# Both mixer output projections moved onto the seven-product wide path, with combination tiles made in the mixer stages and work-pool tags shared

A Trainium2 kernel in Tile, reviewed for correctness before it was run.

## The reference

~~~python
import jax, jax.numpy as jnp
from jax import lax
import numpy as np
D_MODEL = 2048
BATCH = 1
SEQ = 256
DEPTH = 2
CONV_WIDTH = D_MODEL // 2
CONV_GROUPS = 8
CONV_K = 3
SGU_WIDTH = D_MODEL // 2
SGU_GROUPS = 8
SGU_GROUP_DIM = SGU_WIDTH // SGU_GROUPS
SGU_CHUNK = 128
MIX_IN_WIDTH = 3 * CONV_WIDTH + 2 * SGU_WIDTH
N_HEADS = 16
HEAD_DIM = D_MODEL // N_HEADS
MOBA_BLOCK = 256
MOBA_TOPK = 3
Q_CHUNK = 32
D_FF = 4 * D_MODEL
N_EVEN = (DEPTH + 1) // 2
N_ODD = DEPTH // 2
EPS = 1e-6
kernel_name = "hybrid_conv_sgu_moba_block"
def rms_norm(x, g):
    xf = x.astype(jnp.float32)
    y = xf * lax.rsqrt(jnp.mean(xf * xf, axis=-1, keepdims=True) + EPS)
    return (y * g.astype(jnp.float32)).astype(x.dtype)
def alibi_slopes():
    return 2.0 ** (-8.0 * jnp.arange(1, N_HEADS + 1, dtype=jnp.float32) / N_HEADS)
def conv_sgu_mixer(h, w_in, conv_w, sgu_gain, w_s, b_s, w_out):
    B_, S, _ = h.shape
    z = h @ w_in
    gate_b, gate_c, xa, u, v = jnp.split(
        z, [CONV_WIDTH, 2 * CONV_WIDTH, 3 * CONV_WIDTH, 3 * CONV_WIDTH + SGU_WIDTH], axis=-1)
    y = gate_c * xa
    yp = jnp.pad(y, ((0, 0), (CONV_K - 1, 0), (0, 0)))
    conv = yp[:, 0:S, :] * conv_w[:, 0]
    for tap in range(1, CONV_K):
        conv = conv + yp[:, tap:tap + S, :] * conv_w[:, tap]
    a_out = gate_b * conv
    u = jax.nn.gelu(u)
    v = jax.nn.gelu(v).reshape(B_, S // SGU_CHUNK, SGU_CHUNK, SGU_GROUPS, SGU_GROUP_DIM)
    v = rms_norm(v, sgu_gain.reshape(SGU_GROUPS, SGU_GROUP_DIM))
    causal = jnp.tril(jnp.ones((SGU_CHUNK, SGU_CHUNK), dtype=bool))
    w_causal = jnp.where(causal[None], w_s, jnp.zeros_like(w_s))
    mixed = jnp.einsum('gij,bcjgd->bcigd', w_causal, v) + b_s.T[None, None, :, :, None]
    b_out = u * mixed.reshape(B_, S, SGU_WIDTH)
    return jnp.concatenate([a_out, b_out], axis=-1) @ w_out
def moba_attention(q, k, v):
    B_, H, S, hd = q.shape
    s_pad = -(-S // MOBA_BLOCK) * MOBA_BLOCK
    pad = ((0, 0), (0, 0), (0, s_pad - S), (0, 0))
    q, k, v = jnp.pad(q, pad), jnp.pad(k, pad), jnp.pad(v, pad)
    nb = s_pad // MOBA_BLOCK
    topk = min(MOBA_TOPK, nb)
    k_blocks = k.reshape(B_, H, nb, MOBA_BLOCK, hd)
    v_blocks = v.reshape(B_, H, nb, MOBA_BLOCK, hd)
    k_mean = jnp.mean(k_blocks.astype(jnp.float32), axis=3)
    scale = HEAD_DIM ** -0.5
    slopes = alibi_slopes()
    b_ix = jnp.arange(B_)[:, None, None, None]
    h_ix = jnp.arange(H)[None, :, None, None]
    blk_off = jnp.arange(MOBA_BLOCK)
    def chunk(c):
        q0 = c * Q_CHUNK
        qc = lax.dynamic_slice_in_dim(q, q0, Q_CHUNK, axis=2)
        t = q0 + jnp.arange(Q_CHUNK)
        own = q0 // MOBA_BLOCK
        gate = jnp.einsum('bhqd,bhnd->bhqn', qc.astype(jnp.float32), k_mean)
        gate = jnp.where(jnp.arange(nb) < own, gate, -jnp.inf)
        _, idx = lax.top_k(gate, topk)
        valid = jnp.arange(topk) < own
        kg = k_blocks[b_ix, h_ix, idx]
        vg = v_blocks[b_ix, h_ix, idx]
        kpos = idx[..., None] * MOBA_BLOCK + blk_off
        dist_sel = (t[None, None, :, None, None] - kpos).astype(jnp.float32)
        s_sel = (jnp.einsum('bhqd,bhqjkd->bhqjk', qc, kg).astype(jnp.float32) * scale
                 - slopes[None, :, None, None, None] * dist_sel)
        s_sel = jnp.where(valid[:, None], s_sel, -jnp.inf).reshape(B_, H, Q_CHUNK, topk * MOBA_BLOCK)
        k_own = lax.dynamic_index_in_dim(k_blocks, own, axis=2, keepdims=False)
        v_own = lax.dynamic_index_in_dim(v_blocks, own, axis=2, keepdims=False)
        own_pos = own * MOBA_BLOCK + blk_off
        dist_own = (t[:, None] - own_pos[None, :]).astype(jnp.float32)
        s_own = (jnp.einsum('bhqd,bhkd->bhqk', qc, k_own).astype(jnp.float32) * scale
                 - slopes[None, :, None, None] * dist_own)
        s_own = jnp.where(own_pos[None, :] <= t[:, None], s_own, -jnp.inf)
        p = jax.nn.softmax(jnp.concatenate([s_sel, s_own], axis=-1), axis=-1)
        p_sel = p[..., :topk * MOBA_BLOCK].reshape(B_, H, Q_CHUNK, topk, MOBA_BLOCK).astype(v.dtype)
        p_own = p[..., topk * MOBA_BLOCK:].astype(v.dtype)
        return (jnp.einsum('bhqjk,bhqjkd->bhqd', p_sel, vg)
                + jnp.einsum('bhqk,bhkd->bhqd', p_own, v_own))
    outs = lax.map(chunk, jnp.arange(s_pad // Q_CHUNK))
    out = outs.transpose(1, 0, 3, 2, 4).reshape(B_, s_pad, H * hd)
    return out[:, :S]
def moba_mixer(h, w_qkv, q_gain, k_gain, w_o):
    B_, S, _ = h.shape
    qkv = (h @ w_qkv).reshape(B_, S, 3, N_HEADS, HEAD_DIM)
    q = rms_norm(qkv[:, :, 0], q_gain).transpose(0, 2, 1, 3)
    k = rms_norm(qkv[:, :, 1], k_gain).transpose(0, 2, 1, 3)
    v = qkv[:, :, 2].transpose(0, 2, 1, 3)
    return moba_attention(q, k, v) @ w_o
def channel_mlp(h, w_up, w_down):
    a = jax.nn.relu(h @ w_up)
    return (a * a) @ w_down
def setup_inputs(seed: int = 0) -> dict:
    key = jax.random.key(seed)
    ks = jax.random.split(key, 16)
    f32 = jnp.float32
    nrm = lambda k, shape, fan_in: jax.random.normal(k, shape, f32) * (fan_in ** -0.5)
    gain = lambda k, shape: 1.0 + 0.02 * jax.random.normal(k, shape, f32)
    return {
        "x": jax.random.normal(ks[0], (BATCH, SEQ, D_MODEL), f32),
        "mix_norm": gain(ks[1], (DEPTH, D_MODEL)),
        "ffn_norm": gain(ks[2], (DEPTH, D_MODEL)),
        "w_in": nrm(ks[3], (N_EVEN, D_MODEL, MIX_IN_WIDTH), D_MODEL),
        "conv_w": nrm(ks[4], (N_EVEN, CONV_WIDTH, CONV_K), CONV_K),
        "sgu_gain": gain(ks[5], (N_EVEN, SGU_WIDTH)),
        "w_s": nrm(ks[6], (N_EVEN, SGU_GROUPS, SGU_CHUNK, SGU_CHUNK), SGU_CHUNK),
        "b_s": 1.0 + 0.02 * jax.random.normal(ks[7], (N_EVEN, SGU_GROUPS, SGU_CHUNK), f32),
        "w_mix_out": nrm(ks[8], (N_EVEN, D_MODEL, D_MODEL), D_MODEL),
        "w_qkv": nrm(ks[9], (N_ODD, D_MODEL, 3 * D_MODEL), D_MODEL),
        "q_gain": gain(ks[10], (N_ODD, HEAD_DIM)),
        "k_gain": gain(ks[11], (N_ODD, HEAD_DIM)),
        "w_attn_out": nrm(ks[12], (N_ODD, D_MODEL, D_MODEL), D_MODEL),
        "w_up": nrm(ks[13], (DEPTH, D_MODEL, D_FF), D_MODEL),
        "w_down": nrm(ks[14], (DEPTH, D_FF, D_MODEL), D_FF),
    }
def reference(x, mix_norm, ffn_norm, w_in, conv_w, sgu_gain, w_s, b_s, w_mix_out,
              w_qkv, q_gain, k_gain, w_attn_out, w_up, w_down):
    for layer in range(DEPTH):
        i = layer // 2
        h = rms_norm(x, mix_norm[layer])
        if layer % 2 == 0:
            x = x + conv_sgu_mixer(h, w_in[i], conv_w[i], sgu_gain[i], w_s[i], b_s[i], w_mix_out[i])
        else:
            x = x + moba_mixer(h, w_qkv[i], q_gain[i], k_gain[i], w_attn_out[i])
        h = rms_norm(x, ffn_norm[layer])
        x = x + channel_mlp(h, w_up[layer], w_down[layer])
    return x
_drawn_inputs = setup_inputs
def setup_inputs(seed=0):
    import zlib
    import numpy as np
    out = dict(_drawn_inputs(seed))
    spreads = {}
    factors = {'ffn_norm': 2.723, 'sgu_gain': 8.0, 'b_s': 7.413, 'q_gain': 8.0, 'k_gain': 8.0}
    for name, (base, spread) in spreads.items():
        noise = np.random.default_rng([zlib.crc32(name.encode()), seed]).standard_normal(out[name].shape)
        drawn = base * np.exp(spread * noise) if base else spread * noise
        out[name] = __import__('jax').numpy.asarray(drawn.astype(out[name].dtype))
    for name, factor in factors.items():
        out[name] = (out[name] * factor).astype(out[name].dtype)
    return out
~~~

## The kernel before

This version passed the check below.

~~~python
import math
from contextlib import ExitStack
import concourse.bass as bass
import concourse.tile as tile
from concourse import mybir
from concourse.masks import make_identity
from concourse._compat import with_exitstack
F32 = mybir.dt.float32
F32R = mybir.dt.float32r
I32 = mybir.dt.int32
AF = mybir.ActivationFunctionType
ALU = mybir.AluOpType
AX = mybir.AxisListType
P = 128
T = 256
NT = T // P
D = 2048
NB = 512
G = NB // P
NJ = D // NB
HEADS = 16
EPS = 1e-6
MASKED = -1e30
C_MIXG, C_FFNG, C_BS, C_CONV, C_QG, C_KG, C_END = 0, 32, 64, 72, 96, 97, 98
@with_exitstack
def trunk_kernel(ctx: ExitStack, tc, x, xT, vecs, sgu_gain, wsT, w_in, w_mix, w_qkv, w_ao, w_up, w_dn, out):
    nc = tc.nc
    pool = lambda name, bufs=1, **kw: ctx.enter_context(tc.tile_pool(name=name, bufs=bufs, **kw))
    const = pool("const")
    raws = pool("raws", 3)
    parts = pool("parts", 6)
    acts = pool("acts", 4)
    small = pool("small", 4)
    psum = pool("psum", 4, space=bass.MemoryType.PSUM)
    scope = ctx.enter_context(ExitStack())
    def stage(name):
        scope.close()
        return scope.enter_context(tc.tile_pool(name=name, bufs=2))
    work = stage("mix0")
    idle = lambda: None
    pending = []
    def load_chunk(src, first=False):
        raw = first_raw if first else raws.tile([P, G, NB], F32, name="raw")
        if not first:
            nc.sync.dma_start(raw, src)
        got = []
        for h in range(2):
            hi = parts.tile([P, 2, NB], F32R, name="whi")
            lo = parts.tile([P, 2, NB], F32R, name="wlo")
            for a, b in ((0, 1), (1, 2)) if first else ((0, 2),):
                w = raw[:, 2 * h + a:2 * h + b]
                nc.scalar.activation(hi[:, a:b], w, AF.Copy)
                nc.vector.tensor_tensor(lo[:, a:b], w, hi[:, a:b].bitcast(F32), ALU.subtract)
            got += [(hi[:, 0], lo[:, 0]), (hi[:, 1], lo[:, 1])]
        return got
    def unit(acts_t, src, order=(0, 1, 2, 3), first=False, last=False, behind=()):
        ps = [psum.tile([P, NB], F32, name=f"acc{t}", tag="acc") for t in range(NT)]
        for n, c in enumerate(order):
            if callable(acts_t[c]):
                acts_t[c] = acts_t[c]()
            chunk = load_chunk(src[c], first and n == 0)
            for later in behind[n:n + 1]:
                later()
            if n >= 1 and pending:
                pending.pop(0)()
            ahi, alo = parts_of(acts_t[c])
            if last and n == G - 1:
                steps = [(k, t, term) for t in range(NT) for k in range(G) for term in range(3)]
            else:
                steps = [(k, t, term) for k in range(G) for term in range(3) for t in range(NT)]
            for k, t, term in steps:
                hi, lo = chunk[k]
                held, streamed = ((ahi, hi), (ahi, lo), (alo, hi))[term]
                start = n == 0 and k == 0 and term == 0
                stop = n == G - 1 and k == G - 1 and term == 2
                nc.tensor.matmul(ps[t], held[:, k, t * P:(t + 1) * P], streamed, start=start, stop=stop)
        return ps
    def unit_t(acts_t, src, behind=()):
        ps = [psum.tile([P, 2, T], F32, name=f"up{f}", tag="acc" if f < 2 else "tp") for f in range(G)]
        for c in range(G):
            chunk = load_chunk(src[c])
            for later in behind[c:c + 1]:
                later()
            if c >= 1 and pending:
                pending.pop(0)()
            both = acts_t[c]
            for k, (hi, lo) in enumerate(chunk):
                start, stop = c == 0 and k == 0, c == G - 1 and k == G - 1
                for f in range(G):
                    nc.tensor.matmul(ps[f], hi[:, f * P:(f + 1) * P], both[:, k], start=start, stop=False,
                                     skip_group_check=True)
                for f in range(G):
                    nc.tensor.matmul(ps[f][:, 0], lo[:, f * P:(f + 1) * P], both[:, k, 0], start=False, stop=stop,
                                     skip_group_check=True)
        return ps
    def combine(src):
        a11, a21, a12, a22 = src[:, 0, :P], src[:, 0, P:], src[:, 1, :P], src[:, 1, P:]
        s = work.tile([P, 4, P], F32, name="comb", tag="comb", bufs=1)
        nc.vector.tensor_tensor(s[:, 0], a21, a22, ALU.subtract)
        nc.vector.tensor_tensor(s[:, 2], a21, a11, ALU.subtract)
        nc.vector.tensor_tensor(s[:, 1], a11, s[:, 0], ALU.subtract)
        nc.vector.tensor_tensor(s[:, 3], a12, s[:, 1], ALU.subtract)
        both = work.tile([P, 2, 4, P], F32R, name="combs", tag="combs", bufs=4)
        nc.scalar.activation(both[:, 0], s, AF.Copy)
        nc.vector.tensor_tensor(both[:, 1], s, both[:, 0].bitcast(F32), ALU.subtract)
        return both
    def split_weights(w):
        n = w.shape[1]
        hi = parts.tile([P, 2, NB], F32R, name="whi")
        lo = parts.tile([P, 2, NB], F32R, name="wlo")
        nc.scalar.activation(hi[:, :n], w, AF.Copy)
        nc.vector.tensor_tensor(lo[:, :n], w, hi[:, :n].bitcast(F32), ALU.subtract)
        return hi, lo
    SUMS, DRAIN = (0, 2, 4), 6
    def wide(pairs, combs, src, x_of, fresh=False, last=False):
        C = [[psum.tile([P, NB], F32, name=f"c{t}{q}", tag="acc") for q in range(2)] for t in range(NT)]
        mixed = None
        for t in range(NT):
            for q in range(2):
                nc.scalar.activation(C[t][q], x_of(t, q), AF.Copy)
        def product(ps, held, streamed, start, stop):
            for term in range(3):
                h, m = ((0, 0), (0, 1), (1, 0))[term]
                nc.tensor.matmul(ps, held[h], streamed[m], start=start and term == 0, stop=stop and term == 2,
                                 skip_group_check=True)
        for n in range(8):
            raw = raws.tile([P, 2, 2, NB], F32, name="raw")
            for q in range(2):
                nc.sync.dma_start(raw[:, q], src[q][n // 2][:, 2 * (n % 2):2 * (n % 2) + 2])
            pair, i = pairs[n]
            a = lambda k, t: tuple(pair[:, 2 * i + k, m, t * P:(t + 1) * P] for m in range(2))
            cut = lambda both, q: tuple(w[:, q] for w in both)
            if n in SUMS:
                first, stop = n == SUMS[0], n == SUMS[-1]
                s = lambda m: tuple(combs[n][:, h, m] for h in range(2))
                left, right = raw[:, 0], raw[:, 1]
                b11 = split_weights(left[:, 0:1])
                b2 = split_weights(raw[:, :, 1])
                nc.vector.tensor_tensor(left[:, 0], left[:, 0], right[:, 0], ALU.add)
                nc.vector.tensor_tensor(right[:, 0], right[:, 0], right[:, 1], ALU.add)
                nc.vector.tensor_tensor(right[:, 1], left[:, 0], right[:, 1], ALU.add)
                nc.vector.tensor_tensor(left[:, 1], right[:, 1], left[:, 1], ALU.add)
                t13 = split_weights(raw[:, :, 0])
                t42 = split_weights(raw[:, :, 1])
                if first:
                    mixed = {m: psum.tile([P, NB], F32, name=f"p{m}", tag="tp") for m in (1, 5, 7, 6)}
                order = (1, 5, 2, 3, 7, 6, 4) if first and fresh else (1, 5, 7, 6, 2, 3, 4)
                for m in order:
                    held, streamed = {
                        1: (a(0, 0), cut(b11, 0)), 2: (a(1, 0), cut(b2, 0)), 3: (s(3), cut(b2, 1)),
                        4: (a(1, 1), cut(t42, 0)), 5: (s(0), cut(t13, 0)), 6: (s(1), cut(t42, 1)),
                        7: (s(2), cut(t13, 1))}[m]
                    if m in mixed:
                        product(mixed[m], held, streamed, first, stop)
                    else:
                        product({2: C[0][0], 3: C[0][1], 4: C[1][0]}[m], held, streamed, False, False)
            else:
                both = [split_weights(raw[:, :, k]) for k in range(2)]
                if n == DRAIN:
                    s1, u2, u3, w3 = (work.tile([P, NB], F32, name=x, tag=x, bufs=1) for x in ("s1", "u2", "u3", "w3"))
                    nc.scalar.activation(s1, mixed[1], AF.Copy)
                    nc.vector.tensor_tensor(u2, mixed[6], s1, ALU.subtract)
                    nc.vector.tensor_tensor(u3, mixed[7], u2, ALU.add)
                    nc.vector.tensor_tensor(u2, mixed[5], u2, ALU.add)
                    nc.vector.tensor_tensor(w3, mixed[5], u3, ALU.add)
                if n >= DRAIN and pending:
                    pending.pop(0)()
                quadrants = [(t, q) for t in range(NT) for q in range(2)]
                if n == 7:
                    steps = [(t, q, k) for t, q in quadrants for k in range(2)]
                else:
                    steps = [(t, q, k) for k in range(2) for t, q in quadrants]
                for t, q, k in steps:
                    product(C[t][q], a(k, t), cut(both[k], q), False, n == 7 and k == 1)
        for t, q, part, op in ((0, 0, s1, ALU.add), (0, 1, u2, ALU.add), (1, 0, u3, ALU.subtract), (1, 1, w3, ALU.add)):
            w = NB // 2 if last and t and q else NB
            for b in range(0, NB, w):
                xb = x_of(t, q)[:, b:b + w]
                nc.vector.tensor_tensor(xb, C[t][q][:, b:b + w], part[:, b:b + w], op)
                if last is not False:
                    last(t, q, b, xb)
    def act_pair(tag):
        return acts.tile([P, G, 2, T], F32R, name=tag, tag=tag, bufs=4 if tag == "h" else 5)
    def parts_of(pair):
        return pair[:, :, 0], pair[:, :, 1]
    def split(pair, at, src):
        hi, lo = parts_of(pair)
        nc.scalar.activation(hi[at], src, AF.Copy)
        nc.vector.tensor_tensor(lo[at], src, hi[at].bitcast(F32), ALU.subtract)
    def split_scaled(pair, k, src, scale):
        hi, lo = parts_of(pair)
        nc.scalar.activation(hi[:, k], src, AF.Copy, scale=scale)
        nc.vector.scalar_tensor_tensor(lo[:, k], src, scale, hi[:, k].bitcast(F32), ALU.mult, ALU.subtract)
    def tps():
        return psum.tile([P, NB], F32, name="tp", tag="tp")
    def rsqrt_(v, n, name):
        y = small.tile([P, n], F32, name=name)
        a = small.tile([P, n], F32, name=name + "a")
        h = small.tile([P, n], I32, name=name + "i")
        nc.vector.tensor_scalar(h, v.bitcast(I32), 1, None, ALU.logical_shift_right)
        nc.vector.tensor_scalar(y.bitcast(I32), h, -1.0, float(0x5F3759DF), ALU.mult, ALU.add)
        nc.vector.tensor_scalar(v, v, -0.5, None, ALU.mult)
        for _ in range(3):
            nc.vector.tensor_tensor(a, y, y, ALU.mult)
            nc.vector.tensor_tensor(a, a, v, ALU.mult)
            nc.vector.scalar_tensor_tensor(y, a, 1.5, y, ALU.add, ALU.mult)
        return y
    first_raw = raws.tile([P, G, NB], F32, name="raw")
    vec = const.tile([P, C_END], F32, name="vec")
    warm = small.tile([P, 1], F32, name="warm")
    nc.vector.memset(warm, 0.0)
    nc.scalar.activation(warm, warm, AF.Copy)
    nc.scalar.dma_start(vec, vecs)
    ident = const.tile([P, P], F32, name="ident")
    make_identity(nc, ident)
    ones = const.tile([P, P], F32, name="ones")
    nc.vector.memset(ones, 1.0)
    x_sb = [const.tile([P, D], F32, name=f"x{t}") for t in range(NT)]
    wsT_sb = work.tile([P, 8, P], F32, name="wsT_sb", tag="B", bufs=1)
    sg = work.tile([P, 1024], F32, name="sg", tag="A", bufs=1)
    def load_x(j):
        for t in range(NT):
            cols = slice(j * NB, (j + 1) * NB)
            nc.sync.dma_start(x_sb[t][:, cols], x[t * P:(t + 1) * P, cols])
    def load_sgu():
        nc.sync.dma_start(wsT_sb, wsT)
        nc.sync.dma_start(sg, bass.AP(tensor=sgu_gain.tensor, offset=sgu_gain.offset, ap=[[0, P], [1, 1024]]))
        nc.gpsimd.affine_select(out=wsT_sb, in_=wsT_sb, pattern=[[0, 8], [1, P]], compare_op=ALU.is_ge,
                                fill=0.0, base=0, channel_multiplier=-1)
    def stats(ss, j):
        for t in range(NT):
            junk = work.tile([P, NB], F32, name="junk")
            xb = x_sb[t][:, j * NB:(j + 1) * NB]
            nc.vector.scalar_tensor_tensor(junk, xb, 1.0, xb, ALU.mult, ALU.mult, accum_out=ss[:, t, j:j + 1])
    def rstd_of(ss):
        v = small.tile([P, NT], F32, name="var")
        nc.vector.tensor_reduce(v, ss, AX.X, ALU.add)
        nc.vector.tensor_scalar(v, v, 1.0 / D, EPS, ALU.mult, ALU.add)
        return rsqrt_(v, NT, "rstd")
    def norm_block(hT, j, ss, gcol):
        stats(ss, j)
        pending.append(lambda: turn_block(hT, j, gcol))
    def turn_block(hT, j, gcol):
        pair = act_pair("h")
        for half in range(2):
            tp = tps()
            for i in range(2):
                for t in range(NT):
                    c = j * NB + (2 * half + i) * P
                    nc.tensor.transpose(tp[:, i * T + t * P:i * T + (t + 1) * P], x_sb[t][:, c:c + P], ident)
            for i in range(2):
                k = 2 * half + i
                g = gcol + j * G + k
                split_scaled(pair, k, tp[:, i * T:(i + 1) * T], vec[:, g:g + 1])
        hT[j] = pair
    def transposed(src):
        tiles = []
        for half in range(2):
            tp = tps()
            for i in range(2):
                for t in range(NT):
                    c = (2 * half + i) * P
                    nc.tensor.transpose(tp[:, i * T + t * P:i * T + (t + 1) * P], src[t][:, c:c + P], ident)
            tiles.append(tp)
        return tiles
    def split_transposed(src):
        pair = act_pair("a")
        for half, tp in enumerate(transposed(src)):
            split(pair, (slice(None), slice(2 * half, 2 * half + 2)), tp.rearrange("p (k t) -> p k t", k=2))
        return pair
    def scaled(ps, rstd, name, func=AF.Copy, bufs=2):
        got = []
        both = work.tile([P, NT, NB], F32, name=name, tag=name, bufs=bufs)
        for t in range(NT):
            s = both[:, t]
            nc.scalar.activation(s, ps[t], func, scale=rstd[:, t:t + 1])
            got.append(s)
        return got
    def new_ss():
        return small.tile([P, NT, NJ], F32, name="ss")
    def first_block(j):
        xt = acts.tile([P, G, T], F32, name="xt", tag="a", bufs=5)
        if j == 0:
            for k in range(G):
                nc.sync.dma_start(xt[:, k], xT[:, k])
                if k == 0:
                    nc.sync.dma_start(first_raw[:, 0], w_in[2][0][:, 0])
            for k in range(1, G):
                nc.sync.dma_start(first_raw[:, k], w_in[2][0][:, k])
        else:
            nc.sync.dma_start(xt, xT[:, j * G:(j + 1) * G])
        pair = act_pair("h")
        for k in range(G):
            g = C_MIXG + j * G + k
            split_scaled(pair, k, xt[:, k], vec[:, g:g + 1])
        return pair
    hT = [lambda j=j: first_block(j) for j in range(NJ)]
    mixed_in = [None] * 4
    tail = ()
    for half in range(2):
        ps_c = unit(hT, w_in[2 + half], first=half == 0, behind=tail)
        ps_x = unit(hT, w_in[4 + half], behind=[lambda j=j: load_x(j) for j in range(NJ)] if half == 0 else ())
        if half == 0:
            load_sgu()
            ss = new_ss()
            for j in range(NJ):
                stats(ss, j)
            rstd = rstd_of(ss)
        gc = scaled(ps_c, rstd, "gc")
        for t in range(NT):
            nc.vector.scalar_tensor_tensor(gc[t], ps_x[t], rstd[:, t:t + 1], gc[t], ALU.mult, ALU.mult)
        yp = work.tile([P, G, T + 2], F32, name="yp", tag="C", bufs=1)
        conv = work.tile([P, G, T], F32, name="conv", tag="E", bufs=1)
        nc.gpsimd.memset(yp[:, :, 0:2], 0.0)
        def convolve():
            for h2, tp in enumerate(transposed(gc)):
                nc.scalar.activation(yp[:, 2 * h2:2 * h2 + 2, 2:], tp.rearrange("p (k t) -> p k t", k=2), AF.Copy)
            for k in range(G):
                cw = C_CONV + 3 * (half * G + k)
                nc.vector.tensor_scalar(conv[:, k], yp[:, k, 0:T], vec[:, cw:cw + 1], None, ALU.mult)
                for tap in (1, 2):
                    nc.vector.scalar_tensor_tensor(conv[:, k], yp[:, k, tap:tap + T], vec[:, cw + tap:cw + tap + 1],
                                                   conv[:, k], ALU.mult, ALU.add)
        gb = scaled(unit(hT, w_in[half], behind=(idle, convolve)), rstd, "gc")
        def gate():
            for h2, tp in enumerate(transposed(gb)):
                at = conv[:, 2 * h2:2 * h2 + 2]
                nc.vector.tensor_tensor(at, tp.rearrange("p (k t) -> p k t", k=2), at, ALU.mult)
            mixed_in[half] = act_pair("a")
            split(mixed_in[half], (slice(None),), conv)
        v = scaled(unit(hT, w_in[8 + half], behind=(idle, gate)), rstd, "F", AF.Gelu_apprx_tanh, bufs=1)
        v2 = small.tile([P, NT, G], F32, name="v2")
        for t in range(NT):
            junk = work.tile([P, NB], F32, name="junk")
            nc.vector.tensor_tensor(junk, v[t], v[t], ALU.mult)
            nc.vector.tensor_reduce(v2[:, t], junk.rearrange("p (g d) -> p g d", g=G), AX.X, ALU.add)
        v2 = v2.rearrange("p t g -> p (t g)")
        nc.vector.tensor_scalar(v2, v2, 1.0 / P, EPS, ALU.mult, ALU.add)
        rv = rsqrt_(v2, NT * G, "rv")
        for t in range(NT):
            for k in range(G):
                g = half * G + k
                cols = slice(k * P, (k + 1) * P)
                nc.vector.scalar_tensor_tensor(v[t][:, cols], v[t][:, cols], rv[:, t * G + k:t * G + k + 1],
                                               sg[:, g * P:(g + 1) * P], ALU.mult, ALU.mult)
        mix = work.tile([P, NT, NB], F32, name="mix", bufs=1)
        def mix_tokens():
            for t in range(NT):
                m = tps()
                for k in range(G):
                    cols = slice(k * P, (k + 1) * P)
                    nc.tensor.matmul(m[:, cols], wsT_sb[:, half * G + k], v[t][:, cols], start=True, stop=True)
                for k in range(G):
                    b = C_BS + half * G + k
                    cols = slice(k * P, (k + 1) * P)
                    nc.vector.tensor_scalar(mix[:, t, cols], m[:, cols], vec[:, b:b + 1], None, ALU.add)
        u = scaled(unit(hT, w_in[6 + half], behind=(idle, idle, mix_tokens)), rstd, "gc", AF.Gelu_apprx_tanh)
        for t in range(NT):
            nc.vector.tensor_tensor(u[t], u[t], mix[:, t], ALU.mult)
        def turn(half=half, u=u):
            mixed_in[2 + half] = split_transposed(u)
        tail = (idle, turn)
    def project(acts_t, w, order, gcol, behind=()):
        ss = new_ss()
        hT = [None] * NJ
        for j in range(NJ):
            ps = unit(acts_t, w[j], order, behind=behind if j == 0 else ())
            for t in range(NT):
                xb = x_sb[t][:, j * NB:(j + 1) * NB]
                nc.vector.tensor_tensor(xb, ps[t], xb, ALU.add)
            norm_block(hT, j, ss, gcol)
        return hT, rstd_of(ss)
    def mlp(layer, hT, rstd, gcol):
        aT, combs = {}, {}
        rows = work.tile([P, T], F32, name="rows", bufs=1)
        def spread():
            tp = tps()
            for t in range(NT):
                held = work.tile([P, P], F32, name="held", bufs=1)
                nc.vector.tensor_scalar(held, ones, rstd[:, t:t + 1], None, ALU.mult)
                nc.tensor.matmul(tp[:, t * P:(t + 1) * P], held, ident, start=True, stop=True)
            nc.scalar.activation(rows, tp[:, :T], AF.Copy)
        def up(j):
            pair = act_pair("a")
            got = unit_t(hT, w_up[layer, j], (idle, idle, spread) if j == 0 else ())
            for half in range(2):
                r = work.tile([P, 2, T], F32, name="r")
                for f in range(2):
                    ps = got[2 * half + f]
                    nc.scalar.activation(r[:, f], ps[:, 1], AF.Copy)
                    nc.vector.tensor_tensor(r[:, f], ps[:, 0], r[:, f], ALU.add)
                nc.vector.scalar_tensor_tensor(r, r, 0.0, rows.unsqueeze(1).broadcast_to([P, 2, T]), ALU.max, ALU.mult)
                nc.scalar.activation(r, r, AF.Square)
                split(pair, (slice(None), slice(2 * half, 2 * half + 2)), r)
                if 2 * (j % 4) + half in SUMS:
                    combs[2 * j + half] = combine(r)
            aT[j] = pair
        ss = new_ss()
        nxt = [None] * NJ
        done = 0
        for s in range(4):
            while done < min(16, 4 * s + 5):
                up(done)
                done += 1
            for jw in range(2):
                cols = lambda q: slice((2 * jw + q) * NB, (2 * jw + q + 1) * NB)
                def leave(t, q, b, xb):
                    at = (2 * jw + q) * NB + b
                    nc.sync.dma_start(out[t * P:(t + 1) * P, at:at + xb.shape[-1]], xb)
                wide([(aT[4 * s + n // 2], n % 2) for n in range(8)], {n: combs[8 * s + n] for n in SUMS},
                     [w_dn[layer, s, 2 * jw + q] for q in range(2)], lambda t, q: x_sb[t][:, cols(q)], fresh=jw == 0,
                     last=leave if s == 3 and gcol is None else False)
                if s == 3 and gcol is not None:
                    for q in range(2):
                        norm_block(nxt, 2 * jw + q, ss, gcol)
        return (nxt, rstd_of(ss)) if gcol is not None else None
    hT, rstd = project(mixed_in, w_mix, (0, 2, 1, 3), C_FFNG, tail)
    work = stage("mlp0")
    hT, rstd = mlp(0, hT, rstd, C_MIXG + 16)
    work = stage("mix1")
    scale = P ** -0.5
    SEG = ((0, P), (P, P + T))
    dist = const.tile([P, P + T], F32, name="dist")
    for t, (a, b) in enumerate(SEG):
        nc.gpsimd.iota(dist[:, a:b], pattern=[[1, b - a]], base=-t * P, channel_multiplier=-1,
                       allow_small_or_imprecise_dtypes=True)
        nc.gpsimd.affine_select(out=dist[:, a:b], in_=dist[:, a:b], pattern=[[-1, b - a]], compare_op=ALU.is_ge,
                                fill=MASKED, base=t * P, channel_multiplier=1)
    def head_norm(ps, rstd, gain, tag):
        q = scaled(ps, rstd, "gc")
        q2 = small.tile([P, NT, G], F32, name="v2")
        for t in range(NT):
            junk = work.tile([P, NB], F32, name="junk")
            nc.vector.tensor_tensor(junk, q[t], q[t], ALU.mult)
            nc.vector.tensor_reduce(q2[:, t], junk.rearrange("p (g d) -> p g d", g=G), AX.X, ALU.add)
        q2 = q2.rearrange("p t g -> p (t g)")
        nc.vector.tensor_scalar(q2, q2, 1.0 / P, EPS, ALU.mult, ALU.add)
        rq = rsqrt_(q2, NT * G, "rv")
        for t in range(NT):
            for k in range(G):
                cols = slice(k * P, (k + 1) * P)
                nc.vector.tensor_scalar(q[t][:, cols], q[t][:, cols], rq[:, t * G + k:t * G + k + 1], None, ALU.mult)
        def flip():
            qT = work.tile([P, G, T], F32, name="qT", tag=tag, bufs=1)
            for half, tp in enumerate(transposed(q)):
                nc.scalar.activation(qT[:, 2 * half:2 * half + 2], tp.rearrange("p (k t) -> p k t", k=2), AF.Copy,
                                     scale=gain)
            return qT
        return flip
    def scores(hg, qT, kT):
        s = work.tile([P, G, P + T], F32, name="s", tag="A", bufs=1)
        mx = small.tile([P, NT, G], F32, name="mx")
        sm = small.tile([P, NT, G], F32, name="sm")
        for k in range(G):
            slope = 2.0 ** (-8.0 * (hg * G + k + 1) / HEADS)
            tp = tps()
            for t, (a, b) in enumerate(SEG):
                nc.tensor.matmul(tp[:, a:b], qT[:, k, t * P:(t + 1) * P], kT[:, k, 0:b - a], start=True, stop=True)
            nc.vector.scalar_tensor_tensor(s[:, k], dist, slope / scale, tp[:, :P + T], ALU.mult, ALU.add)
        for t, (a, b) in enumerate(SEG):
            nc.vector.tensor_reduce(mx[:, t], s[:, :, a:b], AX.X, ALU.max)
        nc.vector.tensor_scalar(mx, mx, -scale, None, ALU.mult)
        for k in range(G):
            for t, (a, b) in enumerate(SEG):
                nc.scalar.activation(s[:, k, a:b], s[:, k, a:b], AF.Exp, bias=mx[:, t, k:k + 1], scale=scale,
                                     accum_out=sm[:, t, k:k + 1])
        nc.vector.reciprocal(sm, sm)
        for k in range(G):
            for t, (a, b) in enumerate(SEG):
                nc.vector.tensor_scalar(s[:, k, a:b], s[:, k, a:b], sm[:, t, k:k + 1], None, ALU.mult)
        return s
    def attend(s, v):
        def turn(k):
            tp = tps()
            for n, a in enumerate((0, P, 2 * P)):
                nc.tensor.transpose(tp[:, n * P:(n + 1) * P], s[:, k, a:a + P], ident)
            pT = work.tile([P, T + P], F32, name="pT")
            nc.scalar.activation(pT, tp[:, :T + P], AF.Copy)
            return pT
        pair = act_pair("a")
        pTs = [turn(0), turn(1)]
        for half in range(2):
            po = tps()
            for i in range(2):
                k = 2 * half + i
                pT = pTs[k]
                cols = slice(k * P, (k + 1) * P)
                nc.tensor.matmul(po[:, i * T:(i + 1) * T], v[0][:, cols], pT[:, 0:T], start=True, stop=False)
                nc.tensor.matmul(po[:, i * T + P:(i + 1) * T], v[1][:, cols], pT[:, T:T + P], start=False, stop=True)
                if half == 0:
                    pTs.append(turn(k + 2))
            split(pair, (slice(None), slice(2 * half, 2 * half + 2)), po.rearrange("p (k t) -> p k t", k=2))
        return pair
    oT = [None] * 4
    tail = [idle] * G
    for hg in range(4):
        got = {}
        def flip_q():
            got["qT"] = flip()
        def flip_k():
            got["kT"] = flip()
        def softmax():
            got["s"] = scores(hg, got["qT"], got["kT"])
        flip = head_norm(unit(hT, w_qkv[hg], behind=tail), rstd, vec[:, C_QG:C_QG + 1], "B")
        flip = head_norm(unit(hT, w_qkv[4 + hg], behind=(idle, idle, flip_q)), rstd, vec[:, C_KG:C_KG + 1], "C")
        v = scaled(unit(hT, w_qkv[8 + hg], behind=(idle, idle, flip_k, softmax)), rstd, "E", bufs=1)
        def put(hg=hg, got=got, v=v):
            oT[hg] = attend(got["s"], v)
        tail = (idle, put)
    hT, rstd = project(oT, w_ao, (0, 1, 2, 3), C_FFNG + 16, tail)
    work = stage("mlp1")
    mlp(1, hT, rstd, None)
def kernel(**inputs):
    import numpy as np
    import concourse.bacc as bacc
    from concourse.bass_utils import run_bass_kernel_spmd as run
    a = {k: np.asarray(v) for k, v in inputs.items()}
    def blocks(w):
        k, n = w.shape
        w = w.reshape(k // D, 4, G, P, n // NB, NB).transpose(0, 4, 1, 3, 2, 5)
        return np.ascontiguousarray(w)
    x = a["x"].reshape(T, D)
    rows = lambda v, n: v.reshape(n, P).T
    vecs = np.concatenate([
        rows(a["mix_norm"], 32), rows(a["ffn_norm"], 32), a["b_s"][0].T,
        a["conv_w"][0].reshape(8, P, 3).transpose(1, 0, 2).reshape(P, 24),
        rows(a["q_gain"], 1), rows(a["k_gain"], 1)], axis=1)
    laid = {
        "x": x,
        "xT": x.T.reshape(D // P, P, T).transpose(1, 0, 2),
        "vecs": vecs,
        "sgu_gain": a["sgu_gain"],
        "wsT": a["w_s"][0].transpose(2, 0, 1),
        "w_in": blocks(a["w_in"][0])[0],
        "w_mix": blocks(a["w_mix_out"][0])[0],
        "w_qkv": blocks(a["w_qkv"][0])[0],
        "w_ao": blocks(a["w_attn_out"][0])[0],
        "w_up": np.stack([blocks(w)[0] for w in a["w_up"]]),
        "w_dn": np.stack([blocks(w) for w in a["w_down"]]),
    }
    nc = bacc.Bacc("TRN2", target_bir_lowering=False, num_devices=1)
    arrays, args = {}, []
    for name, v in laid.items():
        v = np.ascontiguousarray(v)
        arrays[f"in_{name}"] = v
        args.append(nc.dram_tensor(f"in_{name}", v.shape, mybir.dt.from_np(v.dtype), kind="ExternalInput").ap())
    args.append(nc.dram_tensor("out_dram", (T, D), F32, kind="ExternalOutput").ap())
    with tile.TileContext(nc) as tc:
        trunk_kernel(tc, *args)
    r = run(nc, [arrays], core_ids=[0])
    return r.results[0]["out_dram"].reshape(1, T, D)
~~~

## The change

`project` used to run plain three-term matmuls through `unit`. It now uses `wide`, so three of its eight contraction steps use seven products instead of eight, as the MLP down projection already does. The operand sums are prepared early, in `gate` for the first layer and in `attend` for the second, and looked up by step. To hold the extra tiles, `comb` and `o` share the `junk` slots and the four drain temporaries move into two `gc` tiles. The row statistics move from VectorE to ScalarE.

~~~diff
--- before.py
+++ after.py
@@ -94,9 +94,9 @@
                                      skip_group_check=True)
         return ps
     def combine(src):
         a11, a21, a12, a22 = src[:, 0, :P], src[:, 0, P:], src[:, 1, :P], src[:, 1, P:]
-        s = work.tile([P, 4, P], F32, name="comb", tag="comb", bufs=1)
+        s = work.tile([P, 4, P], F32, name="comb", tag="junk")
         nc.vector.tensor_tensor(s[:, 0], a21, a22, ALU.subtract)
         nc.vector.tensor_tensor(s[:, 2], a21, a11, ALU.subtract)
         nc.vector.tensor_tensor(s[:, 1], a11, s[:, 0], ALU.subtract)
         nc.vector.tensor_tensor(s[:, 3], a12, s[:, 1], ALU.subtract)
@@ -110,10 +110,9 @@
         lo = parts.tile([P, 2, NB], F32R, name="wlo")
         nc.scalar.activation(hi[:, :n], w, AF.Copy)
         nc.vector.tensor_tensor(lo[:, :n], w, hi[:, :n].bitcast(F32), ALU.subtract)
         return hi, lo
-    SUMS, DRAIN = (0, 2, 4), 6
-    def wide(pairs, combs, src, x_of, fresh=False, last=False):
+    def wide(steps, src, x_of, sums=(0, 2, 4), fresh=False, last=False, behind=()):
         C = [[psum.tile([P, NB], F32, name=f"c{t}{q}", tag="acc") for q in range(2)] for t in range(NT)]
         mixed = None
         for t in range(NT):
             for q in range(2):
@@ -122,18 +121,20 @@
             for term in range(3):
                 h, m = ((0, 0), (0, 1), (1, 0))[term]
                 nc.tensor.matmul(ps, held[h], streamed[m], start=start and term == 0, stop=stop and term == 2,
                                  skip_group_check=True)
-        for n in range(8):
+        for n, (at, pair, i, comb) in enumerate(steps):
             raw = raws.tile([P, 2, 2, NB], F32, name="raw")
             for q in range(2):
-                nc.sync.dma_start(raw[:, q], src[q][n // 2][:, 2 * (n % 2):2 * (n % 2) + 2])
-            pair, i = pairs[n]
+                nc.sync.dma_start(raw[:, q], src[q][at // 2][:, 2 * (at % 2):2 * (at % 2) + 2])
+            for later in behind[n:n + 1]:
+                later()
+            pair, comb = pair(), comb()
             a = lambda k, t: tuple(pair[:, 2 * i + k, m, t * P:(t + 1) * P] for m in range(2))
             cut = lambda both, q: tuple(w[:, q] for w in both)
-            if n in SUMS:
-                first, stop = n == SUMS[0], n == SUMS[-1]
-                s = lambda m: tuple(combs[n][:, h, m] for h in range(2))
+            if n in sums:
+                first, stop = n == sums[0], n == sums[-1]
+                s = lambda m: tuple(comb[:, h, m] for h in range(2))
                 left, right = raw[:, 0], raw[:, 1]
                 b11 = split_weights(left[:, 0:1])
                 b2 = split_weights(raw[:, :, 1])
                 nc.vector.tensor_tensor(left[:, 0], left[:, 0], right[:, 0], ALU.add)
@@ -155,23 +156,24 @@
                     else:
                         product({2: C[0][0], 3: C[0][1], 4: C[1][0]}[m], held, streamed, False, False)
             else:
                 both = [split_weights(raw[:, :, k]) for k in range(2)]
-                if n == DRAIN:
-                    s1, u2, u3, w3 = (work.tile([P, NB], F32, name=x, tag=x, bufs=1) for x in ("s1", "u2", "u3", "w3"))
+                if n == 6:
+                    s1, u2, u3, w3 = (y[:, i] for y in [work.tile([P, 2, NB], F32, name="gc") for _ in range(2)]
+                                      for i in range(2))
                     nc.scalar.activation(s1, mixed[1], AF.Copy)
                     nc.vector.tensor_tensor(u2, mixed[6], s1, ALU.subtract)
                     nc.vector.tensor_tensor(u3, mixed[7], u2, ALU.add)
                     nc.vector.tensor_tensor(u2, mixed[5], u2, ALU.add)
                     nc.vector.tensor_tensor(w3, mixed[5], u3, ALU.add)
-                if n >= DRAIN and pending:
+                if n >= 6 and pending:
                     pending.pop(0)()
                 quadrants = [(t, q) for t in range(NT) for q in range(2)]
                 if n == 7:
-                    steps = [(t, q, k) for t, q in quadrants for k in range(2)]
+                    turns = [(t, q, k) for t, q in quadrants for k in range(2)]
                 else:
-                    steps = [(t, q, k) for k in range(2) for t, q in quadrants]
-                for t, q, k in steps:
+                    turns = [(t, q, k) for k in range(2) for t, q in quadrants]
+                for t, q, k in turns:
                     product(C[t][q], a(k, t), cut(both[k], q), False, n == 7 and k == 1)
         for t, q, part, op in ((0, 0, s1, ALU.add), (0, 1, u2, ALU.add), (1, 0, u3, ALU.subtract), (1, 1, w3, ALU.add)):
             w = NB // 2 if last and t and q else NB
             for b in range(0, NB, w):
@@ -230,9 +232,9 @@
     def stats(ss, j):
         for t in range(NT):
             junk = work.tile([P, NB], F32, name="junk")
             xb = x_sb[t][:, j * NB:(j + 1) * NB]
-            nc.vector.scalar_tensor_tensor(junk, xb, 1.0, xb, ALU.mult, ALU.mult, accum_out=ss[:, t, j:j + 1])
+            nc.scalar.activation(junk, xb, AF.Square, accum_out=ss[:, t, j:j + 1])
     def rstd_of(ss):
         v = small.tile([P, NT], F32, name="var")
         nc.vector.tensor_reduce(v, ss, AX.X, ALU.add)
         nc.vector.tensor_scalar(v, v, 1.0 / D, EPS, ALU.mult, ALU.add)
@@ -295,8 +297,9 @@
             split_scaled(pair, k, xt[:, k], vec[:, g:g + 1])
         return pair
     hT = [lambda j=j: first_block(j) for j in range(NJ)]
     mixed_in = [None] * 4
+    sums_in = {}
     tail = ()
     for half in range(2):
         ps_c = unit(hT, w_in[2 + half], first=half == 0, behind=tail)
         ps_x = unit(hT, w_in[4 + half], behind=[lambda j=j: load_x(j) for j in range(NJ)] if half == 0 else ())
@@ -327,8 +330,10 @@
                 at = conv[:, 2 * h2:2 * h2 + 2]
                 nc.vector.tensor_tensor(at, tp.rearrange("p (k t) -> p k t", k=2), at, ALU.mult)
             mixed_in[half] = act_pair("a")
             split(mixed_in[half], (slice(None),), conv)
+            for i in range(2 - half):
+                sums_in[4 * half + i] = combine(conv[:, 2 * i:2 * i + 2])
         v = scaled(unit(hT, w_in[8 + half], behind=(idle, gate)), rstd, "F", AF.Gelu_apprx_tanh, bufs=1)
         v2 = small.tile([P, NT, G], F32, name="v2")
         for t in range(NT):
             junk = work.tile([P, NB], F32, name="junk")
@@ -359,17 +364,18 @@
             nc.vector.tensor_tensor(u[t], u[t], mix[:, t], ALU.mult)
         def turn(half=half, u=u):
             mixed_in[2 + half] = split_transposed(u)
         tail = (idle, turn)
-    def project(acts_t, w, order, gcol, behind=()):
+    def project(acts_t, combs, w, order, gcol, behind):
         ss = new_ss()
         hT = [None] * NJ
-        for j in range(NJ):
-            ps = unit(acts_t, w[j], order, behind=behind if j == 0 else ())
-            for t in range(NT):
-                xb = x_sb[t][:, j * NB:(j + 1) * NB]
-                nc.vector.tensor_tensor(xb, ps[t], xb, ALU.add)
-            norm_block(hT, j, ss, gcol)
+        for jw in range(2):
+            steps = [(at, lambda c=at // 2: acts_t[c], at % 2, lambda at=at: combs.get(at)) for at in order[jw]]
+            wide(steps, [w[2 * jw + q] for q in range(2)],
+                 lambda t, q: x_sb[t][:, (2 * jw + q) * NB:(2 * jw + q + 1) * NB],
+                 sums=(0, 2, 4) if jw else (1, 3, 5), fresh=jw == 0, behind=() if jw else behind)
+            for q in range(2):
+                norm_block(hT, 2 * jw + q, ss, gcol)
         return hT, rstd_of(ss)
     def mlp(layer, hT, rstd, gcol):
         aT, combs = {}, {}
         rows = work.tile([P, T], F32, name="rows", bufs=1)
@@ -391,9 +397,9 @@
                     nc.vector.tensor_tensor(r[:, f], ps[:, 0], r[:, f], ALU.add)
                 nc.vector.scalar_tensor_tensor(r, r, 0.0, rows.unsqueeze(1).broadcast_to([P, 2, T]), ALU.max, ALU.mult)
                 nc.scalar.activation(r, r, AF.Square)
                 split(pair, (slice(None), slice(2 * half, 2 * half + 2)), r)
-                if 2 * (j % 4) + half in SUMS:
+                if 2 * (j % 4) + half in (0, 2, 4):
                     combs[2 * j + half] = combine(r)
             aT[j] = pair
         ss = new_ss()
         nxt = [None] * NJ
@@ -406,16 +412,16 @@
                 cols = lambda q: slice((2 * jw + q) * NB, (2 * jw + q + 1) * NB)
                 def leave(t, q, b, xb):
                     at = (2 * jw + q) * NB + b
                     nc.sync.dma_start(out[t * P:(t + 1) * P, at:at + xb.shape[-1]], xb)
-                wide([(aT[4 * s + n // 2], n % 2) for n in range(8)], {n: combs[8 * s + n] for n in SUMS},
+                wide([(n, lambda n=n: aT[4 * s + n // 2], n % 2, lambda n=n: combs.get(8 * s + n)) for n in range(8)],
                      [w_dn[layer, s, 2 * jw + q] for q in range(2)], lambda t, q: x_sb[t][:, cols(q)], fresh=jw == 0,
                      last=leave if s == 3 and gcol is None else False)
                 if s == 3 and gcol is not None:
                     for q in range(2):
                         norm_block(nxt, 2 * jw + q, ss, gcol)
         return (nxt, rstd_of(ss)) if gcol is not None else None
-    hT, rstd = project(mixed_in, w_mix, (0, 2, 1, 3), C_FFNG, tail)
+    hT, rstd = project(mixed_in, sums_in, w_mix, ((5, 0, 2, 1, 3, 4, 6, 7), (0, 2, 1, 3, 4, 5, 6, 7)), C_FFNG, tail)
     work = stage("mlp0")
     hT, rstd = mlp(0, hT, rstd, C_MIXG + 16)
     work = stage("mix1")
     scale = P ** -0.5
@@ -468,9 +474,9 @@
         for k in range(G):
             for t, (a, b) in enumerate(SEG):
                 nc.vector.tensor_scalar(s[:, k, a:b], s[:, k, a:b], sm[:, t, k:k + 1], None, ALU.mult)
         return s
-    def attend(s, v):
+    def attend(s, v, hg):
         def turn(k):
             tp = tps()
             for n, a in enumerate((0, P, 2 * P)):
                 nc.tensor.transpose(tp[:, n * P:(n + 1) * P], s[:, k, a:a + P], ident)
@@ -488,11 +494,16 @@
                 nc.tensor.matmul(po[:, i * T:(i + 1) * T], v[0][:, cols], pT[:, 0:T], start=True, stop=False)
                 nc.tensor.matmul(po[:, i * T + P:(i + 1) * T], v[1][:, cols], pT[:, T:T + P], start=False, stop=True)
                 if half == 0:
                     pTs.append(turn(k + 2))
-            split(pair, (slice(None), slice(2 * half, 2 * half + 2)), po.rearrange("p (k t) -> p k t", k=2))
+            o = work.tile([P, 2, T], F32, name="o", tag="junk")
+            nc.scalar.activation(o, po.rearrange("p (k t) -> p k t", k=2), AF.Copy)
+            split(pair, (slice(None), slice(2 * half, 2 * half + 2)), o)
+            if half == 0 and hg < 3:
+                sums_o[2 * hg] = combine(o)
         return pair
     oT = [None] * 4
+    sums_o = {}
     tail = [idle] * G
     for hg in range(4):
         got = {}
         def flip_q():
@@ -504,11 +515,11 @@
         flip = head_norm(unit(hT, w_qkv[hg], behind=tail), rstd, vec[:, C_QG:C_QG + 1], "B")
         flip = head_norm(unit(hT, w_qkv[4 + hg], behind=(idle, idle, flip_q)), rstd, vec[:, C_KG:C_KG + 1], "C")
         v = scaled(unit(hT, w_qkv[8 + hg], behind=(idle, idle, flip_k, softmax)), rstd, "E", bufs=1)
         def put(hg=hg, got=got, v=v):
-            oT[hg] = attend(got["s"], v)
+            oT[hg] = attend(got["s"], v, hg)
         tail = (idle, put)
-    hT, rstd = project(oT, w_ao, (0, 1, 2, 3), C_FFNG + 16, tail)
+    hT, rstd = project(oT, sums_o, w_ao, ((1, 0, 3, 2, 5, 4, 6, 7), (0, 1, 2, 3, 4, 5, 6, 7)), C_FFNG + 16, tail)
     work = stage("mlp1")
     mlp(1, hT, rstd, None)
 def kernel(**inputs):
     import numpy as np
~~~

## The check

The check is the build for the chip, then a run in the instruction-level simulator with its race detector on. The run must end, and the outputs must be finite and agree with the reference within bounds. The ways it can end:

A. it passes
B. a data race: two accesses to the same memory (SBUF, PSUM or DRAM) that nothing orders, a PSUM bank conflict among them
C. a semaphore race: a wait that different increments can meet, or an increment or clear that is not ordered with a wait and can change what the wait sees
D. deadlock or hang: instructions wait on each other for ever, whether the build finds the cycle, the simulator stops, or the run times out
E. NaN or inf turns up in an output or on the way
F. wrong values: finite, but they differ from the reference by more than the check allows
G. a read of memory that was never written or still holds another tile's data, or an access out of bounds
H. the build refuses the kernel: no space, an operand or instruction that the hardware rules do not allow, or a check of the builder such as low-precision accumulation
I. the chip stops the program with an error

## The review, before the run

**SBUF space, highest risk.** `combine` now runs while `work` is the `mix0` or `mix1` pool. Each of those pools therefore gains the tag `combs`: `[P, 2, 4, P]` F32R is 4096 bytes per partition, and `bufs=4` makes 16384.

Bytes per partition in the standing pools:
- `raws`: 3 × 8192 = 24576.
- `parts`: 2 tags × 6 × 4096 = 49152.
- `acts`: (4 + 5) × 8192 = 73728.
- `const`: `x0` and `x1` 16384, `dist` 1536, `ident`, `ones` and `vec` about 1.4 KB, so about 19350.
- `small`: about 1.5 KB.
- Sum: about 168300.

`mix0` now holds:
- B, A, E, F and `mix`: 5 × 4096 = 20480.
- C: 4128. `junk`: 4096. `gc`: 8192. `combs`: 16384.
- Sum: 53280.

The total is about 221600, or 216 KiB. The Trainium skill's SBUF page gives 224 KiB active on trn2, and about 208 KiB (212992) once the descriptor scratch is set aside. `mix0` is over by about 8.6 KB. `mix1` needs 50176, about 218500 in total, and is also over.

The old `mix0` was about 205200 and fitted with under 8 KB to spare. Sharing `junk` and `gc` avoids adding another 10 KB, but does not pay for the 16 KB of `combs`. Giving `combs` three slots would still leave both stages over. The MLP stages shrink to about 33.8 KB and fit.

**Combination keys, second risk.** `gate` stores `sums_in[4 * half + i]`. For half 1 this puts sums of `conv[:, 0:2]` under key 4. That data lives in `mixed_in[1]`, which is steps 2 and 3.

`project` takes `acts_t[at // 2]`, so step 4 reads `mixed_in[2]`, the SGU output of half 0. Both orders make step 4 a sums step: position 5 of `(5, 0, 2, 1, 3, 4, 6, 7)` with sums (1, 3, 5), and position 4 of the second order with (0, 2, 4).

The products with `s(0)` to `s(3)` would then mix conv sums with SGU weights and quadrants, and the cross terms would not cancel. Right pairing needs key `2 * half + i` and step 2 among the sums. If the kernel built, the values would be wrong. The attention side is consistent: `sums_o[2 * hg]` gives 0, 2, 4, and both orders place those at the sums positions.

**Checked and found safe**
- PSUM tag `tp`: `later()` runs before `mixed` is created at n = 1, so the transposes or attention tiles take their slots first. The drain at n = 6 frees the four `mixed` banks before `pending.pop(0)()`.
- PSUM tag `acc`: `C` is seeded by ScalarE and accumulated with `start=False`. Earlier `unit` groups wrote all 512 columns of those banks, so the written bits are set, as the skill's PSUM page requires.
- `pending`: two blocks pushed after jw = 0 are popped at n = 6 and 7 of jw = 1. The other two are popped at c = 1 and 2 of the first `unit_t`, before their use.
- `junk` slots: `o`, `comb`, then the next `o` are first written in that order, and each release depends only on earlier work.
- `gc` slots: `u` is last read by `turn` at n = 1, and the drain tiles are written at n = 6.
- `mixed_in[3]` and `oT[3]` are made at n = 1 and first read at n = 6.
- Closures: `at` and `c` are bound as defaults. `jw`, `pair` and `i` are used within their own trip.
- `combs` lifetimes: three live tiles in each mixer stage, four slots.
- Numerics of `stats`: `AF.Square` with `accum_out` gives the same sum.
- Semaphores are all generated by the framework; there are no manual waits.

The place that deserves the least trust is the footprint of the `mix0` pool with `combs` in it. The key `4 * half + i` comes next. The space check comes at build time, so it would be met first.

Chances: A 0.02, B 0.01, C 0.00, D 0.02, E 0.00, F 0.32, G 0.01, H 0.62, I 0.00.

Forecast: H.

## The result

The version was refused by the build.

~~~text
ValueError: Not enough space for pool "mix0" with 52.03125 kb per partition, max_allocated=0 in MemoryType.SB. There was 43.4375 kb per partition left
  Pool allocated at kernel.py:38
  line 560, in kernel: trunk_kernel(tc, *args)
~~~

## The repair

A later version passed the same check. Against the failing version:

~~~diff
--- before.py
+++ after.py
@@ -30,7 +30,7 @@
     raws = pool("raws", 3)
     parts = pool("parts", 6)
     acts = pool("acts", 4)
-    small = pool("small", 4)
+    small = pool("small", 3)
     psum = pool("psum", 4, space=bass.MemoryType.PSUM)
     scope = ctx.enter_context(ExitStack())
     def stage(name):
@@ -93,14 +93,14 @@
                     nc.tensor.matmul(ps[f][:, 0], lo[:, f * P:(f + 1) * P], both[:, k, 0], start=False, stop=stop,
                                      skip_group_check=True)
         return ps
-    def combine(src):
+    def combine(src, n=3):
         a11, a21, a12, a22 = src[:, 0, :P], src[:, 0, P:], src[:, 1, :P], src[:, 1, P:]
         s = work.tile([P, 4, P], F32, name="comb", tag="junk")
         nc.vector.tensor_tensor(s[:, 0], a21, a22, ALU.subtract)
         nc.vector.tensor_tensor(s[:, 2], a21, a11, ALU.subtract)
         nc.vector.tensor_tensor(s[:, 1], a11, s[:, 0], ALU.subtract)
         nc.vector.tensor_tensor(s[:, 3], a12, s[:, 1], ALU.subtract)
-        both = work.tile([P, 2, 4, P], F32R, name="combs", tag="combs", bufs=4)
+        both = work.tile([P, 2, 4, P], F32R, name="combs", tag="combs", bufs=n)
         nc.scalar.activation(both[:, 0], s, AF.Copy)
         nc.vector.tensor_tensor(both[:, 1], s, both[:, 0].bitcast(F32), ALU.subtract)
         return both
@@ -215,8 +215,6 @@
     nc.scalar.dma_start(vec, vecs)
     ident = const.tile([P, P], F32, name="ident")
     make_identity(nc, ident)
-    ones = const.tile([P, P], F32, name="ones")
-    nc.vector.memset(ones, 1.0)
     x_sb = [const.tile([P, D], F32, name=f"x{t}") for t in range(NT)]
     wsT_sb = work.tile([P, 8, P], F32, name="wsT_sb", tag="B", bufs=1)
     sg = work.tile([P, 1024], F32, name="sg", tag="A", bufs=1)
@@ -332,7 +330,7 @@
             mixed_in[half] = act_pair("a")
             split(mixed_in[half], (slice(None),), conv)
             for i in range(2 - half):
-                sums_in[4 * half + i] = combine(conv[:, 2 * i:2 * i + 2])
+                sums_in[2 * half + i] = combine(conv[:, 2 * i:2 * i + 2])
         v = scaled(unit(hT, w_in[8 + half], behind=(idle, gate)), rstd, "F", AF.Gelu_apprx_tanh, bufs=1)
         v2 = small.tile([P, NT, G], F32, name="v2")
         for t in range(NT):
@@ -348,7 +346,6 @@
                 cols = slice(k * P, (k + 1) * P)
                 nc.vector.scalar_tensor_tensor(v[t][:, cols], v[t][:, cols], rv[:, t * G + k:t * G + k + 1],
                                                sg[:, g * P:(g + 1) * P], ALU.mult, ALU.mult)
-        mix = work.tile([P, NT, NB], F32, name="mix", bufs=1)
         def mix_tokens():
             for t in range(NT):
                 m = tps()
@@ -358,10 +355,10 @@
                 for k in range(G):
                     b = C_BS + half * G + k
                     cols = slice(k * P, (k + 1) * P)
-                    nc.vector.tensor_scalar(mix[:, t, cols], m[:, cols], vec[:, b:b + 1], None, ALU.add)
+                    nc.vector.tensor_scalar(v[t][:, cols], m[:, cols], vec[:, b:b + 1], None, ALU.add)
         u = scaled(unit(hT, w_in[6 + half], behind=(idle, idle, mix_tokens)), rstd, "gc", AF.Gelu_apprx_tanh)
         for t in range(NT):
-            nc.vector.tensor_tensor(u[t], u[t], mix[:, t], ALU.mult)
+            nc.vector.tensor_tensor(u[t], u[t], v[t], ALU.mult)
         def turn(half=half, u=u):
             mixed_in[2 + half] = split_transposed(u)
         tail = (idle, turn)
@@ -379,6 +376,8 @@
     def mlp(layer, hT, rstd, gcol):
         aT, combs = {}, {}
         rows = work.tile([P, T], F32, name="rows", bufs=1)
+        ones = work.tile([P, P], F32, name="ones", bufs=1)
+        nc.gpsimd.memset(ones, 1.0)
         def spread():
             tp = tps()
             for t in range(NT):
@@ -399,7 +398,7 @@
                 nc.scalar.activation(r, r, AF.Square)
                 split(pair, (slice(None), slice(2 * half, 2 * half + 2)), r)
                 if 2 * (j % 4) + half in (0, 2, 4):
-                    combs[2 * j + half] = combine(r)
+                    combs[2 * j + half] = combine(r, 4)
             aT[j] = pair
         ss = new_ss()
         nxt = [None] * NJ
@@ -420,13 +419,13 @@
                     for q in range(2):
                         norm_block(nxt, 2 * jw + q, ss, gcol)
         return (nxt, rstd_of(ss)) if gcol is not None else None
-    hT, rstd = project(mixed_in, sums_in, w_mix, ((5, 0, 2, 1, 3, 4, 6, 7), (0, 2, 1, 3, 4, 5, 6, 7)), C_FFNG, tail)
+    hT, rstd = project(mixed_in, sums_in, w_mix, ((4, 0, 5, 1, 3, 2, 6, 7), (0, 4, 1, 5, 2, 3, 6, 7)), C_FFNG, tail)
     work = stage("mlp0")
     hT, rstd = mlp(0, hT, rstd, C_MIXG + 16)
     work = stage("mix1")
     scale = P ** -0.5
     SEG = ((0, P), (P, P + T))
-    dist = const.tile([P, P + T], F32, name="dist")
+    dist = work.tile([P, P + T], F32, name="dist", bufs=1)
     for t, (a, b) in enumerate(SEG):
         nc.gpsimd.iota(dist[:, a:b], pattern=[[1, b - a]], base=-t * P, channel_multiplier=-1,
                        allow_small_or_imprecise_dtypes=True)
@@ -480,7 +479,7 @@
             tp = tps()
             for n, a in enumerate((0, P, 2 * P)):
                 nc.tensor.transpose(tp[:, n * P:(n + 1) * P], s[:, k, a:a + P], ident)
-            pT = work.tile([P, T + P], F32, name="pT")
+            pT = work.tile([P, T + P], F32, name="pT", tag="junk")
             nc.scalar.activation(pT, tp[:, :T + P], AF.Copy)
             return pT
         pair = act_pair("a")
~~~

## Which parts matter

Each of these was run through the same check:

- only the part of the repair at lines 33 to 96 (from `small = pool("small", 4)`) of the failing version: was refused by the build, as before
- only the part of the repair at lines 361 to 382 (from `nc.vector.tensor_scalar(mix[:, t, cols], m[:, cols], vec[:, b:b + 1], `) of the failing version: was refused by the build, as before
- only the part of the repair at lines 429 to 483 (from `dist = const.tile([P, P + T], F32, name="dist")`) of the failing version: was refused by the build, as before
- the repair without its part at lines 103 to 219 (from `both = work.tile([P, 2, 4, P], F32R, name="combs", tag="combs", bufs=4`) of the failing version: was refused by the build, as before
- the repair without its part at lines 429 to 483 (from `dist = const.tile([P, P + T], F32, name="dist")`) of the failing version: was refused by the build, as before

## Why

**The refusal.** The change makes `combine` run while `work` is the `mix0` pool: `gate` calls `combine(conv[:, 2 * i:2 * i + 2])`. Its result tile is `work.tile([P, 2, 4, P], F32R, name="combs", tag="combs", bufs=4)`, which is 4096 bytes per partition and 16384 over four slots. That tag used to exist only in the MLP stages.

`mix0` then holds B, A, E, F and `mix` at 4096 bytes each (20480), C at 4128, `junk` at 4096, `gc` at 8192 and `combs` at 16384. The sum is 53280 bytes, which is exactly the 52.03125 kb of the message. The pool had 43.4375 kb left, or 44480 bytes, so it was 8800 bytes over. Without `combs` it was 36896 bytes and fitted.

`mix1` is over as well: 50176 bytes by the same count. The message names only `mix0`.

**What removes it.** These counts come from the code; only the runs listed above were made.
- `bufs=n` with `n=3` takes 4096 bytes from `combs` in both mixer stages. Three of these tiles are live in each, so three slots serve. The MLP stages keep four through `combine(r, 4)`.
- Deleting `mix` and writing into `v[t]` takes another 4096 bytes from `mix0`. The matmuls are the last readers of the old `v`, so the reuse is sound. `mix0` becomes 45088 bytes, still 608 over the old allowance.
- Moving `dist` (1536) and `ones` (512) out of `const`, and cutting `small` to three slots (at most 384), enlarges what is left to about 46900 bytes.
- Putting `pT` under `junk` takes 3072 bytes from `mix1`. With `dist` added, that stage comes to 44544.

This is a real cure: the footprint shrinks and no check is loosened.

**What the runs of parts show.** The part at lines 33 to 96, the part at 361 to 382 and the part at 429 to 483 are each refused alone. The repair without 103 to 219 (the `combs` slots and the removal of `ones`) is refused. By count, `mix0` is then 49184 against about 46400.

The repair without 429 to 483 is refused too. There `mix0` would fit by a few hundred bytes, but `mix1` would be 46080 against about 45400. Its message is not printed, so that the refusal comes from `mix1` rests on the count.

The cuts to `small` and to `ones` look unnecessary by count. So does moving `dist` once `pT` is shared, provided those two cuts stay. None of this was run separately.

**A second fault, unrelated to space.** `sums_in[4 * half + i]` files the combination of `mixed_in[1]`, first half, under key 4, while step 4 reads `acts_t[4 // 2]`, which is `mixed_in[2]`. Both orders place step 4 at a sums position, so conv sums would be combined with SGU operands.

The repair's `sums_in[2 * half + i]` and the new orders, which place steps 0, 1 and 2 at the sums positions, correct this. The build stopped first, so the wrong values are not run. The key and the order lines save no space.

## On a chip

The refusal came before any program existed, so nothing shown tells what a chip would have done with this layout. By the Trainium skill's SBUF page the total of about 216.5 KiB lies under the 224 KiB of active memory but past the roughly 208 KiB left after the DMA-descriptor scratch. The wrong combination key is an error in the code's own arithmetic and would give wrong values on a chip too (not run).

## The review in hindsight

The review was right, and the step that decided it was adding up every tag of `mix0` with the new one included: its "Sum: 53280" is the tool's 52.03125 kb to the byte. Its overrun of about 8.6 KB matches the 8800 bytes that follow from the message closely, with the limit of about 208 KiB as the yardstick.

It also called `mix1` over and said that three `combs` slots alone would not be enough. The refusal of the repair without lines 429 to 483 is consistent with the first, and the counts bear out the second.

It found the key `4 * half + i` as a separate fault, placed it after the space check and proposed the key that the repair uses. One small slip: the MLP stages come to 34304 bytes rather than about 33.8 KB, because the 512 bytes of `held` seem to be left out. That changes nothing.

## What to carry to other kernels

When a helper that allocates from a shared pool variable starts to be called in another stage, those of its tags that the stage did not yet have are added to that stage's pool with all their slots. Recount bytes times slots for every tag of each stage that gains a call, add the standing pools, and compare with the space usable rather than the physical size. Count the live tiles per stage as well: here four slots were kept where three served. A second pool that is also too large may appear only after the first is repaired, so count all stages at once.
